# A change to a kernel

A Trainium2 kernel in raw Bass for eight cores. Each change is traced through the code before it is run; then its result is given, and at the end why.

## The reference

~~~python
import jax, jax.numpy as jnp
from jax import lax
import numpy as np
D_MODEL = 1024
BATCH = 4
SEQ = 8192
DEPTH = 1
DEC_BATCH = 16
DEC_SEQ = 64
PAST_LEN = 1024
CHUNK = 64
POOL_WINDOWS = (2, 4, 8, 16)
N_POOL_GROUPS = len(POOL_WINDOWS)
POOL_WIDTH = D_MODEL // 2
POOL_GROUP_DIM = POOL_WIDTH // N_POOL_GROUPS
POOL_HIST = max(POOL_WINDOWS) - 1
GMLP_CHUNK = 128
N_GMLP_HEADS = 4
GMLP_WIDTH = D_MODEL - POOL_WIDTH
GMLP_HEAD_DIM = GMLP_WIDTH // N_GMLP_HEADS
MIX_WIDTH = POOL_WIDTH + GMLP_WIDTH
IN_WIDTH = POOL_WIDTH + 2 * GMLP_WIDTH
D_FF = 4 * D_MODEL
EPS = 1e-6
kernel_name = "hymba_pool_gmlp_stream_step"
def _rmsnorm(x, g):
    xf = x.astype(jnp.float32)
    y = xf * lax.rsqrt(jnp.mean(xf * xf, axis=-1, keepdims=True) + EPS)
    return (y * g.astype(jnp.float32)).astype(x.dtype)
def _pool_mixer(a, hist, pos0, pool_w, pool_scale):
    B, T, _ = a.shape
    xc = jnp.concatenate([hist.astype(a.dtype), a], axis=1)
    cs = jnp.cumsum(xc.astype(jnp.float32), axis=1)
    cs0 = jnp.concatenate([jnp.zeros((B, 1, POOL_WIDTH), jnp.float32), cs], axis=1)
    pos = pos0 + jnp.arange(T)
    means = []
    for g, w in enumerate(POOL_WINDOWS):
        sl = slice(g * POOL_GROUP_DIM, (g + 1) * POOL_GROUP_DIM)
        s = cs0[:, POOL_HIST + 1:, sl] - cs0[:, POOL_HIST + 1 - w:POOL_HIST + 1 - w + T, sl]
        cnt = jnp.minimum(pos + 1, w).astype(jnp.float32)
        means.append(s / cnt[None, :, None])
    m = jnp.concatenate(means, axis=-1)
    d = (m - a.astype(jnp.float32)).astype(a.dtype)
    d = d.reshape(B, T, N_POOL_GROUPS, POOL_GROUP_DIM)
    out = jnp.einsum('btgc,gce->btge', d, pool_w).reshape(B, T, POOL_WIDTH) * pool_scale
    new_hist = xc[:, -POOL_HIST:]
    return out, new_hist
def _gmlp_gate(u, v, gmlp_ws, gmlp_b):
    B, T, _ = v.shape
    L = min(T, GMLP_CHUNK)
    idx = jnp.arange(L)
    mask = (idx[None, :] // CHUNK) <= (idx[:, None] // CHUNK)
    wsm = jnp.where(mask[None], gmlp_ws[:, :L, :L], jnp.zeros((), gmlp_ws.dtype))
    vr = v.reshape(B, T // L, L, N_GMLP_HEADS, GMLP_HEAD_DIM)
    mixed = jnp.einsum('gij,bnjgd->bnigd', wsm, vr)
    mixed = mixed + gmlp_b[:, :L].T[None, None, :, :, None]
    return u * mixed.reshape(B, T, GMLP_WIDTH)
def _layer(x, pool_hist, pos0, norm1_g, w_in, pool_w, pool_scale, gmlp_ws, gmlp_b,
           w_out, norm2_g, w_up, w_down):
    h = _rmsnorm(x, norm1_g)
    z = h @ w_in
    a = z[..., :POOL_WIDTH]
    u = jax.nn.gelu(z[..., POOL_WIDTH:POOL_WIDTH + GMLP_WIDTH])
    v = jax.nn.gelu(z[..., POOL_WIDTH + GMLP_WIDTH:])
    pool_out, new_hist = _pool_mixer(a, pool_hist, pos0, pool_w, pool_scale)
    gmlp_out = _gmlp_gate(u, v, gmlp_ws, gmlp_b)
    x = x + jnp.concatenate([pool_out, gmlp_out], axis=-1) @ w_out
    f = _rmsnorm(x, norm2_g) @ w_up
    x = x + jnp.square(jax.nn.relu(f)) @ w_down
    return x, new_hist, v
def setup_inputs(seed: int = 0) -> dict:
    key = jax.random.key(seed)
    ks = jax.random.split(key, 16)
    f32 = jnp.float32
    nrm = lambda k, s, sc: jax.random.normal(k, s, f32) * sc
    return {
        "x_prompt": nrm(ks[0], (BATCH, SEQ, D_MODEL), 1.0),
        "x_sample": nrm(ks[1], (DEC_BATCH, DEC_SEQ, D_MODEL), 1.0),
        "state_pool": nrm(ks[2], (DEPTH, DEC_BATCH, POOL_HIST, POOL_WIDTH), 1.0),
        "norm1_g": 1.0 + nrm(ks[3], (DEPTH, D_MODEL), 0.02),
        "w_in": nrm(ks[4], (DEPTH, D_MODEL, IN_WIDTH), D_MODEL ** -0.5),
        "pool_w": nrm(ks[5], (DEPTH, N_POOL_GROUPS, POOL_GROUP_DIM, POOL_GROUP_DIM), POOL_GROUP_DIM ** -0.5),
        "pool_scale": 1.0 + nrm(ks[6], (DEPTH, POOL_WIDTH), 0.1),
        "gmlp_ws": nrm(ks[7], (DEPTH, N_GMLP_HEADS, GMLP_CHUNK, GMLP_CHUNK), GMLP_CHUNK ** -0.5),
        "gmlp_b": 1.0 + nrm(ks[8], (DEPTH, N_GMLP_HEADS, GMLP_CHUNK), 0.1),
        "w_out": nrm(ks[9], (DEPTH, MIX_WIDTH, D_MODEL), MIX_WIDTH ** -0.5),
        "norm2_g": 1.0 + nrm(ks[10], (DEPTH, D_MODEL), 0.02),
        "w_up": nrm(ks[11], (DEPTH, D_MODEL, D_FF), D_MODEL ** -0.5),
        "w_down": nrm(ks[12], (DEPTH, D_FF, D_MODEL), D_FF ** -0.5),
        "normf_g": 1.0 + nrm(ks[13], (D_MODEL,), 0.02),
    }
def reference(x_prompt, x_sample, state_pool, norm1_g, w_in, pool_w, pool_scale, gmlp_ws,
              gmlp_b, w_out, norm2_g, w_up, w_down, normf_g):
    hp = x_prompt
    hs = x_sample
    pool_p, pool_s, v_s = [], [], []
    for l in range(DEPTH):
        zero_hist = jnp.zeros((hp.shape[0], POOL_HIST, POOL_WIDTH), hp.dtype)
        hp, nhp, _ = _layer(hp, zero_hist, 0, norm1_g[l], w_in[l], pool_w[l], pool_scale[l],
                            gmlp_ws[l], gmlp_b[l], w_out[l], norm2_g[l], w_up[l], w_down[l])
        hs, nhs, vs = _layer(hs, state_pool[l], PAST_LEN, norm1_g[l], w_in[l], pool_w[l],
                             pool_scale[l], gmlp_ws[l], gmlp_b[l], w_out[l], norm2_g[l],
                             w_up[l], w_down[l])
        pool_p.append(nhp)
        pool_s.append(nhs)
        v_s.append(vs)
    y_prompt = _rmsnorm(hp, normf_g)
    y_sample = _rmsnorm(hs, normf_g)
    state_pool_prompt = jnp.stack(pool_p, axis=0)
    state_pool_sample = jnp.stack(pool_s, axis=0)
    state_gmlp_v_sample = jnp.stack(v_s, axis=0)
    return (y_prompt, y_sample, state_pool_prompt, state_pool_sample, state_gmlp_v_sample)
~~~

## The kernel

This version passes the check below. Parts that the changes do not touch are left out, as marked.

~~~python
import contextlib
import numpy as np
import concourse.bass as bass
import concourse.mybir as mybir
from concourse.bass_utils import run_bass_kernel_spmd
F32 = mybir.dt.float32
BF16 = mybir.dt.bfloat16
AF = mybir.ActivationFunctionType
ALU = mybir.AluOpType
NCORES = 8
D = 1024
NTILES = 33
GROUPS = [(0, 3), (3, 2)] + [(5 + 4 * s, 4) for s in range(7)]
NG = len(GROUPS)
LAST = NG - 1
NXS = 9
AW = 560
NRING = 5
# ... lines 19 to 28 left out
class Prog:
# ... lines 30 to 39 left out
    def add(self, eng, fn, reads=(), writes=(), dma=None):
        waits = []
        for r in reads:
            w = self.lastw.get(r)
            if w is not None:
                waits.append(w)
        for wr in writes:
            w = self.lastw.get(wr)
            if w is not None:
                waits.append(w)
            waits.extend(self.readers.get(wr, ()))
        ch = self.engchan[eng] if dma is None else self.chan(dma, 16)
        ch.count += ch.inc
        ev = Ev(ch, ch.count)
        for r in reads:
            self.readers.setdefault(r, []).append(ev)
        for wr in writes:
            self.lastw[wr] = ev
            self.readers[wr] = []
        self.ops[eng].append((fn, waits, ch))
        return ev
    def emit(self, nc, es, final_waits=()):
        for ch in self.chans.values():
            ch.sem = es.enter_context(nc.semaphore(ch.name))
        block = es.enter_context(nc.Block())
        prog = self
        def run(engname, e, final=False):
            waited = {}
            pe_ch = prog.engchan["pe"]
            for fn, waits, chn in prog.ops[engname]:
# ... lines 70 to 75 left out
                for ch, v in need.items():
                    if waited.get(ch, 0) >= v:
                        continue
                    e.wait_ge(ch.sem, v)
                    waited[ch] = v
# ... lines 81 to 86 left out
        def _(e):
            run("pe", e)
        @block.scalar
        def _(e):
            run("act", e)
        @block.vector
        def _(e):
            run("dve", e)
        @block.gpsimd
        def _(e):
            run("pool", e)
        @block.sync
        def _(e):
            run("sp", e, final=True)
def build_nc():
    nc = bass.Bass("TRN2", target_bir_lowering=False)
    def din(name, shape, dt=F32):
# ... lines 104 to 111 stand in the diff
    w_au = din("w_au", [128, 8, 8, 128])
    w_v = din("w_v", [128, 8, 512])
    w_out = din("w_out", [2, 128, 8, 512])
    w_mlp = din("w_mlp", [16, 128, 8, 512])
    pool_wt = din("pool_wt", [128, 4, 128])
    pool_scale = din("pool_scale", [128, 4])
    gmlp_ws = din("gmlp_ws", [128, 4, 128])
    gmlp_b = din("gmlp_b", [4, 128])
    g1 = din("norm1_g", [D])
    g2 = din("norm2_g", [D])
    gf = din("normf_g", [D])
    ident = din("ident", [128, 128])
    invc = din("invc", [128, 64])
    yall = dout("yall", [NTILES * 128, D])
    spp = dout("spp", [128, 4, 15])
    sps = dout("sps", [128, 2, 4, 15])
# ... lines 128 to 133 stand in the diff
            return es.enter_context(nc.sbuf_tensor(name, list(shape), dt))
        XS = sb("XS", [128, NXS, D], F32)
        ST = sb("ST", [128, 32, 512], BF16)
        SB = sb("SB", [128, 16, 256], BF16)
        RING = [sb(f"RING{s}", [128, 8, 512], BF16) for s in range(NRING)]
        WAU = sb("WAU", [128, 8, 8, 128], BF16)
        WV = sb("WV", [128, 8, 512], BF16)
        H2T = sb("H2T", [128, 8, 512], BF16)
        HT = sb("HT", [128, 8, 528], BF16)
        A = sb("A", [128, 4, AW], F32)
        PQ = [sb(f"PQ{j}", [128, AW], F32) for j in range(2)]
        UT = sb("UT", [128, 4, 512], BF16)
        V = sb("V", [128, 4, 512], BF16)
# ... lines 147 to 154 left out
        WSMTS = sb("WSMTS", [128, 4, 128], BF16)
# ... lines 156 to 165 left out
        T0 = SB[:].rearrange("p k t -> p (k t)").rearrange("p (k t) -> p k t", t=512)
# ... lines 167 to 171 left out
        def bank(i):
            return ps[:, i, :]
        def bankbf(i):
            return ps[:, i, :].bitcast(BF16)
        def st_res(lo, hi):
            return [("ST", u) for u in range(lo // 128, (hi + 127) // 128)]
        T0R = [("SB", j) for j in range(8)]
# ... lines 179 to 183 left out
        def xap(i, n, c0=0, c1=D):
# ... lines 185 to 193 left out
        def ht_res(i, n):
            if i == 1:
                return [r for k in range(8) for r in st_res(6144 + k * 256 + n * 128, 6144 + k * 256 + (n + 1) * 128)]
# ... lines 197 to 200 left out
            return MIXP[:, k, t0:t1] if k < 4 else HT[:, k, 16 + t0:16 + t1]
        def mix_res(i, k):
            if i == 0:
                return st_res(k * 384, (k + 1) * 384)
            if i == 1:
                return st_res(8192 + k * 256, 8192 + (k + 1) * 256)
            return [("MIXP", k)] if k < 4 else [("HM", k, n) for n in range(4)]
        def h2t(i):
            return H2T1 if i == 1 else H2T
# ... lines 210 to 216 stand in the diff
            return [(16, 0, ntok(i))]
        def schedule(P, order, record):
            add = P.add
            st = {"wide": True, "front": 0, "up": 0, "hb": 0}
            fin = []
            hbs = {}
            ring_at = {k: n for n, k in enumerate(order)}
            loaded = set()
            def next_front():
                b = st["front"] % 8 if st["wide"] else 5 + st["front"] % 3
                st["front"] += 1
                return b
            def next_up():
                b = st["up"] % 5
                st["up"] += 1
                return b
            def next_hb():
# ... lines 234 to 259 stand in the diff
                if record:
# ... lines 261 to 272 stand in the diff
                                                  accum_out=SS[kind][0:np_, j:j + 1]),
                    reads=res, writes=[("SS", kind, j), "JUNK"])
            def rs(kind, j0, j1, np_=128):
                wr = lambda nm: [(nm, kind, j) for j in range(j0, j1)]
                S, R = SS[kind][0:np_, j0:j1], RS[kind][0:np_, j0:j1]
                add("pool", lambda e: e.tensor_scalar(out=S, in0=S, scalar1=EPS, scalar2=None, op0=ALU.add), writes=wr("SS"))
                add("pool", lambda e: e.tensor_tensor(out=R, in0=S, in1=MHALF[0:np_, 0:j1 - j0], op=ALU.pow),
                    reads=wr("SS") + ["MHALF"], writes=wr("RS"))
            def apply(kind, i, n, gb, gbres):
                hb = next_hb()
                hbs[(kind, i, n)] = hb
                add("dve", lambda e: e.scalar_tensor_tensor(out=HB[hb][:], in0=xap(i, n), scalar=RS[kind][:, n:n + 1], in1=gb[:],
                                                            op0=ALU.mult, op1=ALU.mult),
                    reads=[xres(i, n), ("RS", kind, n), gbres], writes=[("HB", hb)])
            def norm_T(src, res, dst, dst_res, np_=128):
                fb = next_front()
                def tr(e):
                    for k in range(8):
                        i_ = e.transpose(out=bankbf(fb)[:, k * 128:k * 128 + np_], in_=src[0:np_, k * 128:(k + 1) * 128],
# ... lines 292 to 298 left out
            def N1_sq(i, n):
                sq("1", n, xap(i, n), [xres(i, n)])
            def N1_apply(i, n):
                apply("1", i, n, G1B, "G1B")
            def N1_T(i, n):
                hb = hbs[("1", i, n)]
                norm_T(HB[hb], [("HB", hb)], ht(i)[:, :, n * 128:(n + 1) * 128], ht_res(i, n))
            def N2_sq(i, n):
                sq("2", n, xap(i, n), [xres(i, n)])
            def N2_apply(i, n):
                apply("2", i, n, G2B, "G2B")
            def N2_T(i, n):
                hb = hbs[("2", i, n)]
                norm_T(HB[hb], [("HB", hb)], h2t(i)[:, :, n * 128:(n + 1) * 128], h2_res(i, n))
            def load_x(i, n, eng="pool"):
# ... lines 314 to 316 left out
            def WI_au(i, m):
                fb = next_front()
                h0 = 16 if (i == 0 and m < 4) else 0
                T = ntok(i)
                H = ht(i)
                rd = [r for n in range(GROUPS[i][1]) for r in ht_res(i, n)]
                if h0:
                    rd = rd + ["HMh"]
                def mm(e):
                    for k in range(8):
                        rhs = HT[:, k, 0:16 + T] if h0 else H[:, k, 0:T]
                        i_ = e.matmul(bank(fb)[:, 0:h0 + T], lhsT=WAU[:, m, k, :], rhs=rhs, start=(k == 0), stop=(k == 7))
                    return i_
# ... lines 330 to 341 left out
            def WI_v(i, n):
                fb = next_front()
                H = ht(i)
                def mm(e):
                    for k in range(8):
                        i_ = e.matmul(bank(fb)[:, :], lhsT=H[:, k, n * 128:(n + 1) * 128], rhs=WV[:, k, :],
                                      start=(k == 0), stop=(k == 7))
                    return i_
# ... lines 350 to 358 left out
            def PL_pre(i):
                if i != LAST:
                    return
                for s in range(2):
                    c0 = 400 + 80 * s
# ... lines 364 to 367 left out
                for s in range(2):
                    c0 = 465 + 80 * s
                    fin.append(add("sp", lambda e, s=s, c0=c0: e.dma_start(out=sps[:, s], in_=A[:, :, c0:c0 + 15]),
                                   reads=Aall, dma=f"o_sps{s}"))
            def PL(i, g):
                W = AW if i == LAST else 16 + ntok(i)
                src = A[:, g, :]
                cur, curj = None, None
                sh = 1
                for lvl in range(g + 1):
                    dstj = lvl % 2
                    dst = PQ[dstj]
                    lo = 2 * sh - 1
                    base = src if lvl == 0 else cur
                    rd = [("A", g), ("Ah", g)] if lvl == 0 else [("PQ", 1 - dstj)]
# ... lines 383 to 398 left out
            def PL_post(i):
                if i < LAST:
                    T = ntok(i)
                    add("dve", lambda e: e.tensor_copy(out=A[:, :, 0:16], in_=A[:, :, T:T + 16]),
                        reads=[("A", g) for g in range(4)], writes=[("Ah", g) for g in range(4)])
            def gate(i, g):
                fb = next_front()
                nt = GROUPS[i][1]
                T = ntok(i)
                def mm(e):
                    for n in range(nt):
                        wm = WSMTS if (i == LAST and n == 3) else WSMT
                        i_ = e.matmul(bank(fb)[:, n * 128:(n + 1) * 128], lhsT=V[:, n, g * 128:(g + 1) * 128], rhs=wm[:, g, :],
                                      start=True, stop=True)
                    return i_
                add("pe", mm, reads=[("V", n) for n in range(nt)] + ["WSMTa", "WSMTb", "WSMTz"] +
                    (["WSMTS", ("WSMTSd", 0), ("WSMTSd", 1)] if i == LAST else []), writes=[("BANK", fb)])
                npr = nt - 1 if i == LAST else nt
                v3 = lambda a, b, c: bank(fb)[:, a:b].rearrange("p (n c) -> p n c", c=c)
                add("dve", lambda e: e.tensor_tensor(
                    out=v3(0, npr * 128, 128), in0=v3(0, npr * 128, 128),
                    in1=BB[:, g, :].unsqueeze(1).to_broadcast([128, npr, 128]), op=ALU.add),
                    reads=["BB"], writes=[("BANK", fb)])
                if npr < nt:
                    add("dve", lambda e: e.tensor_tensor(
                        out=v3(npr * 128, T, 64), in0=v3(npr * 128, T, 64),
                        in1=BB[:, g, 0:64].unsqueeze(1).to_broadcast([128, 2, 64]), op=ALU.add),
                        reads=["BB"], writes=[("BANK", fb)])
                add("dve", lambda e: e.tensor_tensor(out=mix(i, 4 + g, 0, T), in0=bank(fb)[:, 0:T], in1=UT[:, g, 0:T], op=ALU.mult),
                    reads=[("UT", g)], writes=[("BANK", fb)] + mix_res(i, 4 + g))
            def WO(i, n, hh):
                fb = next_front()
                if i < 2:
# ... lines 432 to 438 stand in the diff
                                      start=(k == 0), stop=(k == 7))
                    return i_
                add("pe", mm, reads=[r for k in range(8) for r in mix_res(i, k)] + wr, writes=[("BANK", fb)])
                x = xap(i, n, hh * 512, (hh + 1) * 512)
                add("dve", lambda e: e.tensor_tensor(out=x, in0=bank(fb)[:, :], in1=x, op=ALU.add),
                    writes=[("BANK", fb), xres(i, n)])
                if i >= 2 and n == GROUPS[i][1] - 1:
                    ring_done(("wo", hh, i))
            def fold(hh, g):
                W = T0 if hh == 0 else T1
                wr = T0R[g:g + 1] if hh == 0 else st_res(12288 + g * 512, 12288 + (g + 1) * 512)
                fb = next_front()
                add("pe", lambda e: e.matmul(bank(fb)[:, :], lhsT=PWT[:, g, :], rhs=W[:, g, :], start=True, stop=True),
                    reads=[("PWT", g)] + wr, writes=[("BANK", fb)])
                add("act", lambda e: e.activation(out=W[:, g, :], in_=bank(fb)[:, :], func=AF.Copy),
                    writes=[("BANK", fb)] + wr)
            def spare(n):
                fb = next_front()
                def mm(e):
                    for k in range(n):
                        i_ = e.matmul(bank(fb)[:, :], lhsT=WSMTS[:, 0, :], rhs=WSMTS[:].rearrange("p g c -> p (g c)"), start=True, stop=True)
                    return i_
                add("pe", mm, reads=["WSMTS"], writes=[("BANK", fb)])
            HID = (lambda j, t0, t1: STF[:, j * 384 + t0:j * 384 + t1], lambda j, t0, t1: STF[:, 6144 + j * 256 + t0:6144 + j * 256 + t1])
            def hid_res(h, j):
                return st_res(j * 384, (j + 1) * 384) if h == 0 else st_res(6144 + j * 256, 6144 + (j + 1) * 256)
            def pair_UP(q, mm_, j, h):
                s = ring_use(("raw", q))
                ub = next_up()
                T = ntok(h)
                HX = h2t(h)
                o = HID[h](j, 0, T)
                def mm(e):
                    for k in range(8):
# ... lines 473 to 479 stand in the diff
            def pair_DN(q, hh, j0, h, n):
                s = ring_use(("raw", q))
                ub = next_up()
                def mm(e):
                    for kk in range(8):
# ... lines 485 to 502 stand in the diff
                s = ring_use(("up", q, i))
                ub = next_up()
                def mm(e):
                    for k in range(8):
# ... lines 507 to 519 stand in the diff
                    [r for k in range(k0, k0 + 4) for r in st_res(k * 512 + rb * 256, k * 512 + (rb + 1) * 256)]
            def ssum(a, b, op, dst, j):
                (aa, ar), (ba, br) = qblk(*a, j), qblk(*b, j)
                oa, orr = (SB[:, j * 4:j * 4 + 4, :], [("SB", 2 * j), ("SB", 2 * j + 1)]) if dst == "SB" else (aa, ar)
                add("dve", lambda e: e.tensor_tensor(out=oa, in0=aa, in1=ba, op=op), reads=ar + br, writes=orr)
            OPER = {1: (0, 0), 2: "SB", 3: (0, 0), 4: (1, 1), 5: "SB", 6: (1, 0), 7: (0, 1)}
            POST = {3: [(0, 1, ALU.add), (1, 1, ALU.add)], 4: [(1, 0, ALU.add)], 5: [(0, 0, ALU.subtract), (0, 1, ALU.add)],
                    7: [(0, 0, ALU.add)], 2: [(1, 0, ALU.add), (1, 1, ALU.subtract)], 1: [(0, 0, ALU.add)],
                    6: [(1, 1, ALU.add)]}
            CONT = {7: 4, 6: 1}
            dnbank = {}
            def DN(i, M, c, n):
                key = ("dn", M, c, i)
                s = ring_use(key)
                if c == 0:
                    dnbank[(M, n)] = dnbank[(CONT[M], n)] if M in CONT else next_up()
                ub = dnbank[(M, n)]
                op = OPER[M]
                k0 = c * 8
                if op == "SB":
                    lh = lambda kk: SB[:, k0 + kk, n * 128:(n + 1) * 128]
                    rd = [("SB", j) for j in range(c * 4, c * 4 + 4)]
                else:
                    rb, kb = op
                    t0 = rb * 256 + n * 128
                    lh = lambda kk: ST[:, kb * 16 + k0 + kk, t0:t0 + 128]
                    rd = [r for kk in range(8) for r in st_res((kb * 16 + k0 + kk) * 512 + t0, (kb * 16 + k0 + kk) * 512 + t0 + 128)]
                def mm(e):
                    for kk in range(8):
                        i_ = e.matmul(bank(ub)[:, :], lhsT=lh(kk), rhs=RING[s][:, kk, :],
# ... lines 550 to 556 stand in the diff
                    for (rb, hh, op_) in POST[M]:
                        x = xap(i, rb * 2 + n, hh * 512, (hh + 1) * 512)
                        add("dve", lambda e, x=x, op_=op_: e.tensor_tensor(out=x, in0=x, in1=bank(ub)[:, :], op=op_),
                            writes=[("BANK", ub), xres(i, rb * 2 + n)])
            def final_sq(i, n):
                sq("f", n, xap(i, n), [xres(i, n)])
            def final_rs(n0, n1):
                rs("f", n0, n1)
            def final_out(i, n, eng="pool", parts=1):
                t = GROUPS[i][0] + n
                w = D // parts
                out = [("XO", slot_x(i, n), p_) for p_ in range(parts)] if parts > 1 else [xres(i, n)]
                for p_ in range(parts):
                    c0, c1 = p_ * w, (p_ + 1) * w
                    x = xap(i, n, c0, c1)
                    add("dve", lambda e, x=x, c0=c0, c1=c1: e.scalar_tensor_tensor(
# ... lines 573 to 607 left out
            rs("1", 0, 1)
            N1_apply(0, 0)
            norm_T(HB[hb_h], [("HB", hb_h)], HT[:, :, 0:16], ["HMh"], 16)
            for n in range(1, 3):
                N1_sq(0, n)
                rs("1", n, n + 1)
                N1_apply(0, n)
                N1_T(0, n - 1)
            N1_T(0, 2)
            for j in range(2):
                add("pool", lambda e, j=j: e.dma_start(out=WV[:, 4 * j:4 * j + 4], in_=w_v[:, 4 * j:4 * j + 4]),
                    writes=[("WV", j)], dma=f"wv{j}")
            add("pool", lambda e: e.dma_start(out=WSMT[0:64], in_=gmlp_ws[0:64]), writes=["WSMTa"], dma="su8")
            add("pool", lambda e: e.dma_start(out=WSMT[64:128, :, 64:128], in_=gmlp_ws[64:128, :, 64:128]),
                writes=["WSMTb"], dma="su9")
# ... lines 623 to 630 stand in the diff
                    N1_sq(1, m - 4)
                    rs("1", m - 4, m - 3)
            PL(0, 0)
            PL(0, 1)
            for n in range(2):
                N1_apply(1, n)
                N1_T(1, n)
            for g in range(2, 4):
                PL(0, g)
            PL_post(0)
            for m in range(4):
                WI_au(1, m)
            for n in range(3):
                WI_v(0, n)
# ... lines 645 to 698 left out
            for c in range(2):
                uq = [2 * c, 2 * c + 1, 2 * c + 4, 2 * c + 5]
                main, sides = [], {}
# ... lines 702 to 742 left out
                else:
# ... lines 744 to 749 left out
                    for hh in range(2):
                        for n in range(4):
                            side(15 + hh * 4 + n, L(WO, 2, n, hh))
                    for n in range(4):
                        side(21 + n, L(N2_sq, 2, n))
                    side(23, L(rs, "2", 0, 2))
                    side(25, L(rs, "2", 2, 4))
                    for n in range(4):
                        side(nup + 2 + n, L(N2_apply, 2, n))
                        side(nup + 4 + n, L(N2_T, 2, n))
                    for n in range(3):
                        side(nup + 16 + n, L(final_sq, 0, n))
                    side(nup + 18, L(final_rs, 0, 3))
                    for n in range(3):
                        side(nup + 19, L(final_out, 0, n))
                run(main, sides)
# ... lines 766 to 834 stand in the diff
        schedule(Prog(), order, True)
        P = Prog()
        fin = schedule(P, order, False)
        P.emit(nc, es, final_waits=fin)
    return nc
_NC_CACHE = {}
def kernel(x_prompt, x_sample, state_pool, norm1_g, w_in, pool_w, pool_scale, gmlp_ws, gmlp_b,
           w_out, norm2_g, w_up, w_down, normf_g):
    f32 = np.float32
# ... lines 844 to 846 left out
    B, S, _ = x_prompt.shape
# ... lines 848 to 888 left out
    res = run_bass_kernel_spmd(nc, in_maps, core_ids=list(range(NCORES)))
    rs = res.results
# ... lines 891 to 905 left out
~~~

## The check

Each version is built for the chip and then run in the instruction-level simulator with its race detector on. The run must end, and the outputs must be finite and agree with the reference within bounds. A version can fail by a data race, a semaphore race, a deadlock, NaN or inf, wrong values, a read of memory that it has not written, or a refusal by the build. The simulator fills memory that was never written with NaN and refuses most reads of bytes that still belong to an earlier tile.

## Change 1, to the kernel above

~~~diff
--- before.py
+++ after.py
@@ -104,8 +104,8 @@
         return nc.dram_tensor(name, list(shape), dt, kind="ExternalInput").ap()
     def dout(name, shape, dt=F32):
         return nc.dram_tensor(name, list(shape), dt, kind="ExternalOutput").ap()
-    def scratch(name):
-        return nc.dram_tensor(name, [128, 8, 512], BF16, kind="Internal").ap()
+    def scratch(name, k=8):
+        return nc.dram_tensor(name, [128, k, 512], BF16, kind="Internal").ap()
     xall = din("xall", [NTILES * 128, D])
     xh = din("xh", [16, D])
     hist = din("hist", [128, 4, 2, 15])
@@ -128,6 +128,7 @@
     vs = dout("vs", [128, 512])
     SCR = {("up", q): scratch(f"scr_up{q}") for q in range(8)}
     SCR.update({("dn", M, c): scratch(f"scr_dn{M}_{c}") for M in range(1, 8) for c in range(2)})
+    SCR.update({("um", M, q): scratch(f"scr_um{M}_{q}", 4) for M in range(1, 8) for q in range(4)})
     SCR.update({("wo", hh): scratch(f"scr_wo{hh}") for hh in range(2)})
     with contextlib.ExitStack() as es:
         def sb(name, shape, dt):
@@ -210,7 +211,8 @@
         def h2_res(i, n):
             if i == 1:
                 return [r for k in range(8) for r in st_res(10240 + k * 256 + n * 128, 10240 + k * 256 + (n + 1) * 128)]
-            return [("H2T", n)]
+            return [("H2T", n, kh) for kh in range(2)]
+        EX = [SB[:].rearrange("p k t -> p (k t)")[:, v * 1024:(v + 1) * 1024].rearrange("p (k t) -> p k t", t=256) for v in range(3)]
         def segs(i):
             if i == LAST:
                 return [(16, 0, 384), (416, 384, 64), (496, 448, 64)]
@@ -234,26 +236,39 @@
                 j = st["hb"] % 3
                 st["hb"] += 1
                 return j
-            def ring_load(at):
-                if at >= len(order):
+            def rgr(s):
+                return [("RING", s, 0), ("RING", s, 1)]
+            def halves(key):
+                return 1 if key[0] == "um" else 2
+            pos, owner = {}, {}
+            for key in order:
+                p_ = len(owner)
+                pos[key] = p_
+                for x in range(halves(key)):
+                    owner[p_ + x] = key
+            freed = set(range(-2 * NRING, 0))
+            def ring_load(key):
+                if key in loaded or any(pos[key] + x - 2 * NRING not in freed for x in range(halves(key))):
                     return
-                key = order[at]
-                s = at % NRING
+                s, h = pos[key] // 2 % NRING, pos[key] % 2
                 loaded.add(key)
+                src = key[:-1]
                 if key[0] == "raw":
                     q = key[1]
-                    add("pool", lambda e: e.dma_start(out=RING[s][:], in_=w_mlp[q]), writes=[("RING", s)], dma=f"ringc{s}")
+                    add("pool", lambda e: e.dma_start(out=RING[s][:], in_=w_mlp[q]), writes=rgr(s), dma=f"ringc{s}")
+                elif key[0] == "um":
+                    add("sp", lambda e: e.dma_start(out=RING[s][:, 4 * h:4 * h + 4], in_=SCR[src]),
+                        reads=[("SCR", src)], writes=[("RING", s, h)], dma=f"ringh{s}_{h}")
                 else:
-                    src = key[:-1]
                     add("sp", lambda e: e.dma_start(out=RING[s][:], in_=SCR[src]),
-                        reads=[("SCR", src)], writes=[("RING", s)], dma=f"ring{s}")
+                        reads=[("SCR", src)], writes=rgr(s), dma=f"ring{s}")
             def raw_store(at):
                 if at < 0 or at >= len(order) or order[at][0] != "raw":
                     return
-                q, s = order[at][1], at % NRING
+                q, s = order[at][1], pos[order[at]] // 2 % NRING
                 dst = ("up", q) if q < 8 else ("dn", 2, q - 8) if q in (8, 9) else ("dn", 5, q - 14) if q in (14, 15) else None
                 if dst is not None:
-                    scr_store(dst, RING[s][:], [("RING", s)], f"scrstc{s}", "pool")
+                    scr_store(dst, RING[s][:], rgr(s), f"scrstc{s}", "pool")
             def scr_store(key, ap, res, dma, eng="sp"):
                 add(eng, lambda e: e.dma_start(out=SCR[key], in_=ap), reads=res, writes=[("SCR", key)], dma=dma)
             def ring_use(key):
@@ -261,12 +276,17 @@
                     if key not in ring_at:
                         ring_at[key] = len(order)
                         order.append(key)
-                    return 0
+                    return 0 if halves(key) == 2 else (0, 0)
                 assert key in loaded, key
-                return ring_at[key] % NRING
+                s = pos[key] // 2 % NRING
+                return s if halves(key) == 2 else (s, pos[key] % 2)
             def ring_done(key):
                 if not record:
-                    ring_load(ring_at[key] + NRING)
+                    for x in range(halves(key)):
+                        freed.add(pos[key] + x)
+                    for x in range(halves(key)):
+                        if pos[key] + x + 2 * NRING in owner:
+                            ring_load(owner[pos[key] + x + 2 * NRING])
                     raw_store(ring_at[key] + 1)
             def sq(kind, j, ap, res, np_=128):
                 add("act", lambda e: e.activation(out=JUNK[0:np_], in_=ap, func=AF.Square, scale=1.0 / 32,
@@ -432,7 +452,7 @@
                     W, wr = (T0, T0R) if hh == 0 else (T1, T1R)
                 else:
                     s = ring_use(("wo", hh, i))
-                    W, wr = RING[s], [("RING", s)]
+                    W, wr = RING[s], rgr(s)
                 def mm(e):
                     for k in range(8):
                         i_ = e.matmul(bank(fb)[:, :], lhsT=mix(i, k, n * 128, (n + 1) * 128), rhs=W[:, k, :],
@@ -473,7 +493,7 @@
                         i_ = e.matmul(bank(ub)[:, 0:T], lhsT=RING[s][:, k, mm_ * 128:(mm_ + 1) * 128], rhs=HX[:, k, 0:T],
                                       start=(k == 0), stop=(k == 7))
                     return i_
-                add("pe", mm, reads=[r for n in range(GROUPS[h][1]) for r in h2_res(h, n)] + [("RING", s)], writes=[("BANK", ub)])
+                add("pe", mm, reads=[r for n in range(GROUPS[h][1]) for r in h2_res(h, n)] + rgr(s), writes=[("BANK", ub)])
                 add("act", lambda e: e.activation(out=o, in_=bank(ub)[:, 0:T], func=AF.Relu),
                     writes=[("BANK", ub)] + hid_res(h, j))
                 add("dve", lambda e: e.tensor_tensor(out=o, in0=o, in1=o, op=ALU.mult), writes=hid_res(h, j))
@@ -485,18 +505,18 @@
                         i_ = e.matmul(bank(ub)[:, :], lhsT=HID[h](j0 + kk, n * 128, (n + 1) * 128), rhs=RING[s][:, kk, :],
                                       start=(kk == 0), stop=(kk == 7))
                     return i_
-                add("pe", mm, reads=[r for kk in range(8) for r in hid_res(h, j0 + kk)] + [("RING", s)], writes=[("BANK", ub)])
+                add("pe", mm, reads=[r for kk in range(8) for r in hid_res(h, j0 + kk)] + rgr(s), writes=[("BANK", ub)])
                 x = xap(h, n, hh * 512, (hh + 1) * 512)
                 add("dve", lambda e: e.tensor_tensor(out=x, in0=bank(ub)[:, :], in1=x, op=ALU.add),
                     writes=[("BANK", ub), xres(h, n)])
             def wsum(M, c, qa, qb, op, dst):
                 sa, sb_ = ring_use(("raw", qa)), ring_use(("raw", qb))
                 if dst is None:
-                    o, wr, ch = RING[sa], [("RING", sa)], f"scrst{sa}"
+                    o, wr, ch = RING[sa], rgr(sa), f"scrst{sa}"
                 else:
                     o, wr, ch = (T0, T0R, "scrstw0") if dst == 0 else (T1, T1R, "scrstw1")
                 add("dve", lambda e: e.tensor_tensor(out=o[:], in0=RING[sa][:], in1=RING[sb_][:], op=op),
-                    reads=[("RING", sa), ("RING", sb_)], writes=wr)
+                    reads=rgr(sa) + rgr(sb_), writes=wr)
                 scr_store(("dn", M, c), o[:], wr, ch)
             def UP(i, m):
                 q = m // 4
@@ -507,13 +527,100 @@
                         i_ = e.matmul(bank(ub)[:, :], lhsT=RING[s][:, k, (m % 4) * 128:(m % 4 + 1) * 128], rhs=H2T[:, k, :],
                                       start=(k == 0), stop=(k == 7))
                     return i_
-                add("pe", mm, reads=[("H2T", n) for n in range(4)] + [("RING", s)], writes=[("BANK", ub)])
+                add("pe", mm, reads=[r for n in range(4) for r in h2_res(i, n)] + rgr(s), writes=[("BANK", ub)])
                 rr = st_res(m * 512, (m + 1) * 512)
                 add("act", lambda e: e.activation(out=ST[:, m, :], in_=bank(ub)[:, :], func=AF.Relu),
                     writes=[("BANK", ub)] + rr)
                 add("dve", lambda e: e.tensor_tensor(out=ST[:, m, :], in0=ST[:, m, :], in1=ST[:, m, :], op=ALU.mult), writes=rr)
-                if m % 4 == 3:
-                    ring_done(("up", q, i))
+            def usum(q):
+                ka, kb = ("up", q, 2), ("up", q + 4, 2)
+                sa, sb_ = ring_use(ka), ring_use(kb)
+                RA, RB = RING[sa], RING[sb_]
+                ra, rb = rgr(sa), rgr(sb_)
+                vr = [("V", n) for n in range(4)]
+                add("dve", lambda e: e.tensor_tensor(out=T0[:], in0=RA[:], in1=RB[:], op=ALU.add), reads=ra + rb, writes=T0R)
+                add("dve", lambda e: e.tensor_tensor(out=V[:], in0=RA[:, 0:4, :], in1=RB[:, 4:8, :], op=ALU.add),
+                    reads=ra[0:1] + rb[1:2], writes=vr)
+                add("dve", lambda e: e.tensor_tensor(out=RA[:, 4:8, :], in0=RA[:, 4:8, :], in1=RA[:, 0:4, :], op=ALU.subtract),
+                    reads=ra[0:1], writes=ra[1:2])
+                scr_store(("um", 4, q), RA[:, 4:8], ra[1:2], f"scrum3_{sa}")
+                add("dve", lambda e: e.tensor_tensor(out=RB[:, 0:4, :], in0=RB[:, 0:4, :], in1=RB[:, 4:8, :], op=ALU.subtract),
+                    reads=rb[1:2], writes=rb[0:1])
+                scr_store(("um", 3, q), RB[:, 0:4], rb[0:1], f"scrum4_{sb_}")
+                add("dve", lambda e: e.tensor_scalar(out=RA[:, 0:4, :], in0=RA[:, 0:4, :], scalar1=-1.0, scalar2=None, op0=ALU.mult), writes=ra[0:1])
+                scr_store(("um", 2, q), RA[:, 0:4], ra[0:1], f"scrum5_{sa}")
+                add("dve", lambda e: e.tensor_scalar(out=RB[:, 4:8, :], in0=RB[:, 4:8, :], scalar1=-1.0, scalar2=None, op0=ALU.mult), writes=rb[1:2])
+                scr_store(("um", 5, q), RB[:, 4:8], rb[1:2], f"scrum6_{sb_}")
+                ring_done(ka)
+                ring_done(kb)
+                scr_store(("um", 7, q), T0[:, 4:8], T0R[4:8], "scrum0", "pool")
+                scr_store(("um", 6, q), T0[:, 0:4], T0R[0:4], "scrum1", "pool")
+                scr_store(("um", 1, q), V[:], vr, "scrum2", "pool")
+            def hq(rb, kh):
+                return H2T[:, kh * 4:kh * 4 + 4, rb * 256:(rb + 1) * 256], [("H2T", n, kh) for n in (2 * rb, 2 * rb + 1)]
+            def esum(j, v):
+                (a11, r11), (a12, r12), (a21, r21), (a22, r22) = hq(0, 0), hq(0, 1), hq(1, 0), hq(1, 1)
+                ew = lambda v: [("SB", 2 * v), ("SB", 2 * v + 1)]
+                o, x, y, op, rd, wr = ((EX[2], a11, a12, ALU.add, r11 + r12, ew(2)), (EX[1], a21, a22, ALU.add, r21 + r22, ew(1)),
+                                       (EX[0], a11, a22, ALU.add, r11 + r22, ew(0)), (a12, a12, a22, ALU.subtract, r22, r12),
+                                       (a21, a21, a11, ALU.subtract, r11, r21))[v]
+                add("dve", lambda e: e.tensor_tensor(out=o, in0=x, in1=y, op=op), reads=rd, writes=wr)
+            def uprod(i, b, M, op, res, ub, first, last):
+                key = ("um", M, b // 2, i)
+                c0 = (b % 2) * 256
+                s, h = ring_use(key)
+                def mm(e):
+                    for u in range(2):
+                        for k in range(4):
+                            i_ = e.matmul(bank(ub)[:, u * 256:(u + 1) * 256], lhsT=RING[s][:, h * 4 + k, c0 + u * 128:c0 + (u + 1) * 128],
+                                          rhs=op[:, k, :], start=(first and k == 0), stop=(last and k == 3), skip_group_check=True)
+                    return i_
+                add("pe", mm, reads=res + [("RING", s, h)], writes=[("BANK", ub)])
+                if b % 2 == 1:
+                    ring_done(key)
+            def US1(i, b):
+                p11, p22 = b % 2, 2 + b % 2
+                uprod(i, b, 4, *hq(1, 1), p11, True, False)
+                uprod(i, b, 3, *hq(0, 0), p22, True, False)
+                add("act", lambda e: e.activation(out=PQ[b % 2][:, 0:512], in_=bank(p22), func=AF.Copy),
+                    writes=[("BANK", p22), ("PQ", b % 2)])
+                add("dve", lambda e: e.tensor_tensor(out=PQ[b % 2][:, 0:512], in0=bank(p11), in1=PQ[b % 2][:, 0:512], op=ALU.add),
+                    writes=[("BANK", p11), ("PQ", b % 2)])
+            def crow(b, hh, rb):
+                m = hh * 16 + 2 * b
+                return ST[:, m:m + 2, rb * 256:(rb + 1) * 256], [r for k in (m, m + 1) for r in st_res(k * 512 + rb * 256, k * 512 + (rb + 1) * 256)]
+            def v2(ap):
+                return ap.rearrange("p (u t) -> p u t", t=256)
+            def US2(i, b):
+                p11, p22 = b % 2, 2 + b % 2
+                uprod(i, b, 5, EX[2], [("SB", 4), ("SB", 5)], p11, False, False)
+                uprod(i, b, 2, EX[1], [("SB", 2), ("SB", 3)], p22, False, False)
+                for hh, rb, pb in ((1, 0, p11), (0, 1, p22)):
+                    o, orr = crow(b, hh, rb)
+                    add("dve", lambda e, o=o, pb=pb: e.tensor_tensor(out=o, in0=v2(PQ[b % 2][:, 0:512]), in1=v2(bank(pb)), op=ALU.subtract),
+                        reads=[("PQ", b % 2)], writes=[("BANK", pb)] + orr)
+            def US3(i, b):
+                p11, p22 = b % 2, 2 + b % 2
+                uprod(i, b, 7, *hq(0, 1), p11, False, True)
+                uprod(i, b, 6, *hq(1, 0), p22, False, True)
+                uprod(i, b, 1, EX[0], [("SB", 0), ("SB", 1)], 4, True, True)
+                add("act", lambda e: e.activation(out=PQ[b % 2][:, 0:512], in_=bank(4), func=AF.Copy),
+                    writes=[("BANK", 4), ("PQ", b % 2)])
+                for hh, rb, pb in ((0, 0, p11), (1, 1, p22)):
+                    o, orr = crow(b, hh, rb)
+                    add("dve", lambda e, o=o, pb=pb: e.tensor_tensor(out=o, in0=v2(bank(pb)), in1=v2(PQ[b % 2][:, 0:512]), op=ALU.add),
+                        reads=[("PQ", b % 2)], writes=[("BANK", pb)] + orr)
+                m = 16 + 2 * b
+                add("act", lambda e: e.activation(out=ST[:, m:m + 2, :], in_=ST[:, m:m + 2, :], func=AF.Relu),
+                    writes=st_res(m * 512, (m + 2) * 512))
+            def USQ(b):
+                m = 2 * b
+                add("dve", lambda e: e.scalar_tensor_tensor(out=ST[:, m:m + 2, :], in0=ST[:, m:m + 2, :], scalar=0.0, in1=ST[:, m:m + 2, :],
+                                                            op0=ALU.max, op1=ALU.mult),
+                    writes=st_res(m * 512, (m + 2) * 512))
+                m2 = 16 + 2 * b
+                add("act", lambda e: e.activation(out=ST[:, m2:m2 + 2, :], in_=ST[:, m2:m2 + 2, :], func=AF.Square),
+                    writes=st_res(m2 * 512, (m2 + 2) * 512))
             def qblk(rb, kb, j):
                 k0 = kb * 16 + j * 4
                 return ST[:, k0:k0 + 4, rb * 256:(rb + 1) * 256], \
@@ -550,7 +657,7 @@
                                       start=(c == 0 and kk == 0 and M not in CONT), stop=(c == 1 and kk == 7),
                                       skip_group_check=(M in CONT))
                     return i_
-                add("pe", mm, reads=rd + [("RING", s)], writes=[("BANK", ub)])
+                add("pe", mm, reads=rd + rgr(s), writes=[("BANK", ub)])
                 if n == 1:
                     ring_done(key)
                 if c == 1:
@@ -623,8 +730,8 @@
             for hh, (W, wr) in enumerate(((T0, T0R), (T1, T1R))):
                 add("pool", lambda e, hh=hh, W=W: e.dma_start(out=W, in_=w_out[hh]), writes=wr, dma=f"wout{hh}")
             if not record:
-                for at in range(NRING):
-                    ring_load(at)
+                for key in order[0:NRING]:
+                    ring_load(key)
             for m in range(8):
                 WI_au(0, m)
                 if m in (4, 5):
@@ -766,69 +873,92 @@
             for i in range(2, NG):
                 j = i + 1
                 main, sides = [], {}
+                plain = i == 2
                 side = lambda k, *fs: sides.setdefault(k, []).extend(fs)
-                for m in range(32):
-                    main.append(L(UP, i, m))
+                if plain:
+                    for p_ in range(4):
+                        for m in list(range(4 * p_, 4 * p_ + 4)) + list(range(16 + 4 * p_, 20 + 4 * p_)):
+                            main.append(L(UP, i, m))
+                else:
+                    for b in range(8):
+                        main.append(L(US2, i, b))
+                        if b:
+                            side(len(main) - 1, L(USQ, b - 1))
+                        if b < 7:
+                            main.append(L(US1, i, b + 1))
+                        main.append(L(US3, i, b))
+                    side(len(main) - 1, L(USQ, 7))
+                d0 = len(main)
+                main.append(lambda: st.update(up=0))
                 for M in (3, 4, 5, 7, 2):
                     for c in range(2):
                         for n in range(2):
                             main.append(L(DN, i, M, c, n))
-                if i < LAST:
-                    for M in (1, 6):
+                for M in (1, 6):
+                    for n in range(2):
                         for c in range(2):
-                            for n in range(2):
-                                main.append(L(DN, i, M, c, n))
-                else:
-                    for M in (1, 6):
-                        for n in range(2):
-                            for c in range(2):
-                                main.append(L(DN, i, M, c, n))
-                prev = [(0, 0), (0, 1), (0, 2), (1, 0), (1, 1)] if i == 2 else [(i - 1, n) for n in range(4)]
-                if i == 2:
+                            main.append(L(DN, i, M, c, n))
+                if plain:
                     side(0, *[L(final_sq, 1, n) for n in range(2)], L(final_rs, 0, 2))
                     side(2, *[L(final_out, 1, n) for n in range(2)])
+                    for n in range(4):
+                        side(2, L(load_x, j, n))
+                    tn = dict(sq=range(12, 16), ap=range(18, 22), tr=range(20, 24), v=range(38, 42), au=range(30, 38), pl=(34, 35, 36, 37))
                 else:
-                    side(0, L(final_sq, i - 1, 0), L(final_sq, i - 1, 1), L(final_rs, 0, 2))
-                    side(1, L(final_sq, i - 1, 2), L(final_sq, i - 1, 3), L(final_rs, 2, 4))
-                    for n in range(4):
-                        side(2 + n // 2, L(final_out, i - 1, n))
+                    for n in (2, 3):
+                        side(n - 2, L(final_sq, i - 1, n), L(final_rs, n, n + 1))
+                    side(1, L(final_out, i - 1, 2))
+                    if j < NG:
+                        for n in range(1, 4):
+                            side((0, 2, 5)[n - 1], L(load_x, j, n))
+                    side(6, L(final_out, i - 1, 3))
+                    tn = dict(sq=(1, 4, 6, 10), ap=(3, 6, 9, 12), tr=(5, 8, 11, 14), v=(7, 10, 13, 18), au=(15, 16, 17, 17, 19, 20, 21, 22), pl=(18, 18, 21, 22))
+                d = lambda k: d0 + 1 + k
                 for t in range(4):
-                    side(16 + 4 * t + 3, L(ssum, (0, 0), (0, 1), ALU.add, "SB", t))
-                    side(32 + t, L(ssum, (0, 1), (1, 1), ALU.subtract, None, t))
-                    side(43 + t // 2, L(ssum, (1, 0), (1, 1), ALU.add, "SB", t))
-                    side(46 + t // 2, L(ssum, (1, 0), (0, 0), ALU.subtract, None, t))
-                    side(48 + t // 2, L(ssum, (0, 0), (1, 1), ALU.add, None, t))
+                    if plain:
+                        side(8 * t + 7, L(usum, t))
+                    side(d(1 + t), L(ssum, (0, 0), (0, 1), ALU.add, "SB", t))
+                    side(d(6 + t), L(ssum, (0, 1), (1, 1), ALU.subtract, None, t))
+                    side(d(11 + t // 2), L(ssum, (1, 0), (1, 1), ALU.add, "SB", t))
+                    side(d(14 + t // 2), L(ssum, (1, 0), (0, 0), ALU.subtract, None, t))
+                    side(d(16 + t // 2), L(ssum, (0, 0), (1, 1), ALU.add, None, t))
+                if i < LAST:
+                    if i + 2 < NG:
+                        side(d(4), L(load_x, i + 2, 0))
+                    for n in range(2):
+                        side(d(21 + 2 * n), L(final_sq, i, n), L(final_rs, n, n + 1))
+                        side(d(24 + 2 * n), L(final_out, i, n))
                 if j < NG:
                     for n in range(4):
-                        side(6, L(load_x, j, n))
-                        side(17 + n, L(N1_sq, j, n))
-                        side(21 + n, L(N1_apply, j, n))
-                        side(23 + n, L(N1_T, j, n))
-                    side(18, L(rs, "1", 0, 2))
-                    side(20, L(rs, "1", 2, 4))
+                        side(tn["sq"][n], L(N1_sq, j, n), L(rs, "1", n, n + 1))
+                        side(tn["ap"][n], L(N1_apply, j, n))
+                        side(tn["tr"][n], L(N1_T, j, n))
+                        side(tn["v"][n], L(WI_v, j, n))
                     for m in range(8):
-                        side(27 + m, L(WI_au, j, m))
-                    for n in range(4):
-                        side(35 + n, L(WI_v, j, n))
-                    side(31, L(PL_pre, j))
+                        side(tn["au"][m], L(WI_au, j, m))
+                    side(tn["pl"][0], L(PL_pre, j))
                     for g in range(4):
-                        side(31 + g, L(PL, j, g))
-                        side(39 + g // 2, L(gate, j, g))
-                    side(35, L(PL_post, j))
+                        side(tn["pl"][g], L(PL, j, g))
+                    side(tn["pl"][3], L(PL_post, j))
+                    w0 = 13 if plain else 10
+                    for g in range(4):
+                        side(d(w0 - 4 + g // 2), L(gate, j, g))
                     for hh in range(2):
                         for n in range(4):
-                            side(43 + hh * 4 + n, L(WO, j, n, hh))
+                            side(d(w0 + hh * 4 + n), L(WO, j, n, hh))
                     for n in range(4):
-                        side(48 + n, L(N2_sq, j, n))
-                        side(53 + n, L(N2_apply, j, n))
-                        side(55 + n, L(N2_T, j, n))
-                    side(49, L(rs, "2", 0, 2))
-                    side(51, L(rs, "2", 2, 4))
+                        side(d(w0 + 4 + n), L(N2_sq, j, n), L(rs, "2", n, n + 1))
+                        side(d(w0 + 6 + n), L(N2_apply, j, n))
+                        side(d(w0 + 8 + n), L(N2_T, j, n))
+                    side(d(w0 + 11), L(esum, j, 0))
+                    side(d(w0 + 12), L(esum, j, 1), L(esum, j, 2))
+                    side(d(w0 + 13), L(esum, j, 3), L(esum, j, 4))
+                    side(d(26), L(US1, j, 0))
                 else:
-                    for k, n in ((53, 0), (55, 1), (57, 2)):
-                        side(k, L(final_sq, i, n), L(final_rs, n, n + 1))
-                        side(k + 2, L(final_out, i, n, "sp"))
-                    side(59, L(final_sq, i, 3), L(final_rs, 3, 4), L(final_out, i, 3, "sp", 2))
+                    for k, n in ((21, 0), (23, 1), (25, 2)):
+                        side(d(k), L(final_sq, i, n), L(final_rs, n, n + 1))
+                        side(d(k + 2), L(final_out, i, n, "sp"))
+                    side(d(27), L(final_sq, i, 3), L(final_rs, 3, 4), L(final_out, i, 3, "sp", 2))
                 run(main, sides)
             return fin
         order = []
~~~

### Trace

1. Hunks in order.
- `scratch` gets a `k`, and 28 new DRAM tensors `("um", M, q)` of [128,4,512] appear.
- `h2_res` splits each H2T resource into `kh` 0 and 1. `EX` gives three [128,4,256] views of SB.
- The ring becomes 10 half-slots, with `pos`, `owner` and `freed`. A "um" key takes one half and every other key takes two. `("RING", s)` becomes `rgr(s)` in the WO, pair, wsum, UP and DN code.
- `usum` builds the weight combinations in T0 (which is SB), V and the ring slots, and stores them.
- `hq`, `esum`, `uprod`, `US1`, `US2`, `US3` and `USQ` form a seven-product up projection in banks 0 to 4, with PQ as scratch.
- The first ring fill goes by key.
- Group 2 keeps plain UP. Groups 3 to LAST use US1/US2/US3. The side schedule is renumbered around `d0`.

2. Could a two-half key straddle two slots? Within a group the um keys are first used as 4,3,5,2,7,6,1 for q = 0, then again for q = 1, 2, 3. That is 28 halves, an even number, and in the groups with um keys the WO keys fall only among the DN steps. Full keys therefore keep even positions, and `pos // 2 % NRING` names one slot.

3. Is each um key loaded before its use? Put the first at relative position 0.
- First trip: `US1(j, 0)` at d(26) needs -10 and -9 freed. Those halves belong to dn2 c1, whose last use is DN 19.
- Middle: 2_1 (position 10) needs 4_0, released by US1(1) before US2(2). 4_2 (position 14) needs 7_0, released by US3(1) before US1(4).
- Last: dn3 c0 (28, 29) needs 7_2 and 6_2, released by US3(5).
`assert key in loaded` holds on these trips.

4. Does a um load read DRAM that was never written? `usum(t)` runs at sides 7, 15, 23 and 31 of group 2. In it `ring_done(kb)` precedes the stores of um 7, 6 and 1, but the loads it can start are only five full slots ahead, in the DN part. The first um load comes after dn2 c1 is freed, so `reads=[("SCR", src)]` finds every writer.

5. Is SB shared safely? `EX[v]` covers elements 1024v to 1024v+1023, which are resources 2v and 2v+1 of 512 elements each, as `ew` names. M=2 last reads SB at DN 19. With w0 = 10 the esums stand at d(21) to d(23), with w0 = 13 at d(24) to d(26), always later. The next ssum into SB comes at d(1), after US3(7). T0 and V in `usum` carry T0R and `("V", n)`, so the stores are waited for before each rewrite.

6. Does PL destroy PQ while a US value lives there? Main index 3b is US2(b), 3b+1 is US1(b+1) and 3b+2 is US3(b). PL is at 18, 18, 21 and 22. After index 18, US2(6) has consumed PQ[0] and US3(5) has consumed PQ[1]. US1(7) writes PQ[1] only at 19, and US2(7) consumes it at 21 before the third PL. Index 22 is the last US3. Nothing live is lost.

7. Banks: `st.update(up=0)` gives M3 banks 0 and 1, M4/M7 banks 2 and 3, M5 banks 4 and 0, M2 banks 1 and 2, M1/M6 banks 3 and 4. US1(j,0) takes banks 0 and 2 at d(26), both drained. Later pairs are (1,3) and (0,2), with bank 4 for M=1. Side work takes 5 to 7 in the narrow mode. Every access names its `("BANK", b)`, so no unordered engine pair appears here. DVE reads one PSUM tensor per instruction, which is legal.

8. What must a bank hold over the three stages? `usum` stores um5 as the negated half. After US1, p11 = M4 and PQ = M3 + M4. After US2, p11 must be M4 - M5, so that `in0=v2(PQ...), in1=v2(bank(pb)), op=ALU.subtract` yields M3 + M5. After US3, p11 must be M4 - M5 + M7, and adding M1 completes the first block. The algebra therefore needs bank data to accumulate across calls.

9. Does `uprod` keep that accumulation? Its flag is `start=(first and k == 0)` inside `for u in range(2)`. Call US1(3, 0) on bank 0 with first=True:
- u=0, k=0: start clears the bank's bits and writes columns 0:256. k=1..3 accumulate there, and the bits of 0:256 are set.
- u=1, k=0: start is again true. The Trainium skill's PSUM page states that such a matmul clears the written bits of the whole 2 KiB bank on the quadrants it writes, and leaves the data. Columns 0:256 keep M4 but their bits are now clear. Columns 256:512 are written and their bits set.
The US1 read of bank 0 is still right, since the data stands.

10. US2(3, 0) then calls `uprod(i, b, 5, ..., p11, False, False)`. At u=0, k=0 start is false and the bits of columns 0:256 are clear, so the matmul overwrites M4 with its own product. k=1..3 accumulate on that. The half holds -M5 instead of M4 - M5. At u=1 the bits are set and the sum is right. The same happens in p22: columns 0:256 hold -M2 instead of M3 - M2.

11. Effect: for u=0, the (1,0) block becomes M3 + M4 + M5 instead of M3 + M5, and the (0,1) block gains an M3. US3 adds M7 and M6 with the bits now set, so the two diagonal blocks lack M4 and M3. The first 128 hidden columns of each 256-wide pair are wrong for b = 0..7 in groups 3 to 8, before Relu and the square. `skip_group_check=True` suppresses a complaint about open groups. The M=1 product has first and last in one call and both halves complete, so bank 4 is right.

12. Could it be NaN instead? Every overwritten column holds a finite product of loaded weights, and its read follows four matmuls. The damage stays finite and enters `yall` for most tiles.

13. Remaining places: x slots are modulo 9. Load (j,3) at side 5 reuses tile (i-1, 2), whose output is at side 1, and load (i+2,0) at d(4) follows the output of (i-1,3) at side 6. HB rotates over 3 with T(n) before apply(n+2). The bodies of `run` and `L` are left out; the sides are taken as following their main entry, which the ring asserts need.

14. Weighing: ring order, DRAM order, PQ reuse and banks hold on the printed lines. The second start within one bank is certain on every schedule and corrupts accumulated products by whole terms. The forecast is finite wrong values.

Verdict before the run: it gives wrong values (chance of passing: 6 in 100).

### Result

The version gave wrong values.

~~~text
output 0 (4, 8192, 1024): relative error 5.028e-01 (under 2e-2 is asked for); farthest at (0, 6135, 622): 2.4412126541137695 for -0.8720929026603699
output 1 (16, 64, 1024): relative error 5.930e-01 (under 2e-2 is asked for); farthest at (2, 23, 897): 0.36415305733680725 for 3.2068657875061035
output 2 (1, 4, 15, 512): relative error 2.369e-03 (under 2e-2 is asked for); farthest at (0, 3, 13, 359): -1.067366123199463 for -1.0774537324905396
output 3 (1, 16, 15, 512): relative error 2.353e-03 (under 2e-2 is asked for); farthest at (0, 7, 13, 321): 1.0268703699111938 for 1.016323447227478
output 4 (1, 16, 64, 512): relative error 2.435e-03 (under 2e-2 is asked for); farthest at (0, 10, 8, 152): 1.3622781038284302 for 1.374497652053833
~~~

## Trying a fix

Steps 9 and 10 found it: in `uprod`, the u=1 start clears the bits behind columns 0:256. Outputs 0 and 1, at 5.028e-01 and 5.930e-01, hold `yall` tiles; outputs 2 to 4 stay near 2.4e-03. A repair needs one start per bank.

~~~diff
--- before.py
+++ after.py
@@ -574,5 +574,5 @@
                         for k in range(4):
                             i_ = e.matmul(bank(ub)[:, u * 256:(u + 1) * 256], lhsT=RING[s][:, h * 4 + k, c0 + u * 128:c0 + (u + 1) * 128],
-                                          rhs=op[:, k, :], start=(first and k == 0), stop=(last and k == 3), skip_group_check=True)
+                                          rhs=op[:, k, :], start=(first and u == 0 and k == 0), stop=(last and k == 3), skip_group_check=True)
                     return i_
                 add("pe", mm, reads=res + [("RING", s, h)], writes=[("BANK", ub)])
~~~

With u=0, k=0 as the only start, columns 256:512 have clear bits when u=1 begins, so its first matmul overwrites and the next three add. US2 and US3 then find all bits set and accumulate. The seven products recombine correctly into the four blocks on paper. No load, wait or buffer changes. The remaining risk is bf16 rounding of the weight and activation sums against 2e-2, which looks small. Chance of passing: 93 in 100.

The patched version passed the check.

The patched version passed, so the start flag alone accounted for both wrong outputs; it was not run on a chip. The patch cures the fault: every product still runs, and each half's first matmul now overwrites or adds as the algebra asks. It gives up nothing of the change. Among the printed matmuls no other place needs mending: the several starts of `gate` in one bank belong to finished single products.

## Why change 1 failed

The Trainium skill's PSUM page gives the rule: a start clears the written bits, not the data, of the whole 2 KiB bank on the quadrants it writes. While accumulations are open in two column halves of one bank on the same quadrants, only the first matmul issued there may therefore carry start; the other half then finds clear bits and overwrites by itself.

Before the change `UP` and `DN` filled all 512 columns with each matmul, so a start cleared no other half's bits, and the `CONT` products continued in their bank without one.

The skill reports the same bit behaviour as measured on trn2, so a chip would be harmed too; that is not run.

The trace in hindsight. The verdict was right, and steps 9 to 11 decided it, with the block algebra matching the code.

Step 4 is false in "only five full slots ahead, in the DN part". Group 2 takes the up keys as 0, 4, 1, 5, 2, 6, 3, 7, so releasing 0 and 4 loads up 6 and 3, and releasing 1 loads up 7. Only later releases reach the DN keys. No um load starts there, so its conclusion stands.

The index formula of step 6 fails for b = 7: no US1(8) exists, so US3(7) stands at 22 and not at 3b+2, as the step's own "Index 22 is the last US3" has it. Its conclusion stands.

Step 13 rests on left-out lines: the modulo-9 x slots, and the bodies of `run` and `L`.

The patched version changes only the start flag, and the check raised nothing against the ring, PQ and SB orders examined in steps 2 to 7.

To carry over. When a change accumulates into several column parts of one PSUM bank on the same quadrants, check that no start is issued there while another part holds a partial sum that later matmuls must add to. Such a start leaves the other part's data in place but makes its next matmul overwrite instead of add.
